# A change to a kernel

A Trainium2 kernel in raw Bass. Each change is traced through the code before it is run; then its result is given, and at the end why.

## The inputs

From the reference program:

~~~python
D_MODEL = 1024
BATCH = 1
SEQ = 512
DEPTH = 1
DEC_BATCH = 8
DEC_SEQ = 8
PAST_LEN = 1024
PAGE_SIZE = 128
N_META = 16
HA = 4
DQK = 64
DVA = 128
HB = 4
DKB = 128
DVB = 128
CONV_W = 4
CHUNK = 64
QA_W = HA * 2 * DQK
KA_W = HA * 2 * DQK
VA_W = HA * DVA
CONV_DIM = HB * DKB * 2 + HB * DVB
Z_W = HB * DVB
PROJ_W = QA_W + KA_W + VA_W + CONV_DIM + Z_W + 2 * HB
MIX_W = HA * DVA + HB * DVB
HP = 8
NK = 128
N_EXPERTS = NK * NK
DPK = 256
PEER_TOPK = 16
PEER_BLOCK = 128
Q_BLOCK = 128
EPS = 1e-6
kernel_name = 'hymba_diffattn_gdn_peer_step'
_drawn_inputs = setup_inputs
def setup_inputs(seed: int = 0) -> dict:
    key = jax.random.key(seed)
    ks = jax.random.split(key, 32)
    f32 = jnp.float32
    def nrm(k, shape, s):
        return jax.random.normal(k, shape, f32) * s
    n_pages = PAST_LEN // PAGE_SIZE
    n_used = DEC_BATCH * n_pages
    n_pool = n_used + (n_used + 3) // 4
    page_table = jax.random.permutation(ks[6], n_pool)[:n_used].reshape(DEC_BATCH, n_pages).astype(jnp.int32)
    a_log = jnp.log(jax.random.uniform(ks[16], (DEPTH, HB), f32, 1.0, 16.0))
    dt = jnp.exp(jax.random.uniform(ks[17], (DEPTH, HB), f32, math.log(1e-3), math.log(1e-1)))
    dt_bias = dt + jnp.log(-jnp.expm1(-dt))
    return {
        'x_prompt': nrm(ks[0], (BATCH, SEQ, D_MODEL), 1.0),
        'x_sample': nrm(ks[1], (DEC_BATCH, DEC_SEQ, D_MODEL), 1.0),
        'cache_k': nrm(ks[2], (DEPTH, n_pool, PAGE_SIZE, HA, 2 * DQK), 1.0),
        'cache_v': nrm(ks[3], (DEPTH, n_pool, PAGE_SIZE, HA, DVA), 1.0),
        'state_ssm': nrm(ks[4], (DEPTH, DEC_BATCH, HB, DVB, DKB), 0.1),
        'state_conv': nrm(ks[5], (DEPTH, DEC_BATCH, CONV_W - 1, CONV_DIM), 1.0),
        'page_table': page_table,
        'meta_tokens': nrm(ks[7], (N_META, D_MODEL), 1.0),
        'norm1': 1.0 + nrm(ks[8], (DEPTH, D_MODEL), 0.05),
        'w_in': nrm(ks[9], (DEPTH, D_MODEL, PROJ_W), D_MODEL ** -0.5),
        'conv_w': nrm(ks[10], (DEPTH, CONV_W, CONV_DIM), CONV_W ** -0.5),
        'q_norm': 1.0 + nrm(ks[11], (DEPTH, DQK), 0.05),
        'k_norm': 1.0 + nrm(ks[12], (DEPTH, DQK), 0.05),
        'lam_q1': nrm(ks[13], (DEPTH, DQK), 0.1),
        'lam_k1': nrm(ks[14], (DEPTH, DQK), 0.1),
        'lam_q2': nrm(ks[15], (DEPTH, DQK), 0.1),
        'lam_k2': nrm(ks[18], (DEPTH, DQK), 0.1),
        'attn_subln': 1.0 + nrm(ks[19], (DEPTH, DVA), 0.05),
        'a_log': a_log,
        'dt_bias': dt_bias,
        'gdn_norm': 1.0 + nrm(ks[20], (DEPTH, DVB), 0.05),
        'w_out': nrm(ks[21], (DEPTH, MIX_W, D_MODEL), MIX_W ** -0.5),
        'norm2': 1.0 + nrm(ks[22], (DEPTH, D_MODEL), 0.05),
        'peer_wq': nrm(ks[23], (DEPTH, D_MODEL, HP * DPK), D_MODEL ** -0.5),
        'peer_keys': nrm(ks[24], (DEPTH, HP, 2, NK, DPK // 2), (DPK // 2) ** -0.5),
        'peer_u': nrm(ks[25], (DEPTH, N_EXPERTS, D_MODEL), D_MODEL ** -0.5),
        'peer_v': nrm(ks[26], (DEPTH, N_EXPERTS, D_MODEL), 0.3),
    }
def setup_inputs(seed=0):
    import zlib
    import numpy as np
    out = dict(_drawn_inputs(seed))
    spreads = {}
    factors = {'lam_q2': 4.916}
    for name, (base, spread) in spreads.items():
        noise = np.random.default_rng([zlib.crc32(name.encode()), seed]).standard_normal(out[name].shape)
        drawn = base * np.exp(spread * noise) if base else spread * noise
        out[name] = __import__('jax').numpy.asarray(drawn.astype(out[name].dtype))
    for name, factor in factors.items():
        out[name] = (out[name] * factor).astype(out[name].dtype)
    return out
~~~

## The kernel

This version passes the check below. Parts that the changes do not touch are left out, as marked.

~~~python
from contextlib import ExitStack
import numpy as np
import concourse.bass as bass
from concourse import mybir
from concourse.alu_op_type import AluOpType as ALU
F32 = mybir.dt.float32
I32 = mybir.dt.int32
U32 = mybir.dt.uint32
U16 = mybir.dt.uint16
ACT = mybir.ActivationFunctionType
AX = mybir.AxisListType
D = 1024
KC = D // 128
SEQ, META = 512, 16
NPOS = META + SEQ
DB, DS = 8, 8
NSAMP = DB * DS
PAST, PAGE = 1024, 128
NPG = PAST // PAGE
NH = 4
DQ = 64
HD = 128
HW = NH * HD
# ... lines 24 to 27 left out
NT = PT + 1
MROW = NSAMP
LAST = NSAMP + META
TOK = PT * 128 + LAST
# ... lines 32 to 35 left out
HP, NK, TOPK = 8, 128, 16
# ... lines 37 to 54 left out
LAST_OF = [max(n for n, unit in enumerate(UNITS) if unit[2] == v) for v in range(len(VISITS))]
# ... lines 56 to 58 left out
QK = [("k", PT), ("q", PT)] + [("k", t) for t in range(PT)] + [("q", t) for t in range(PT)]
# ... lines 60 to 73 stand in the diff
def tables():
# ... lines 75 to 117 left out
def columns(table):
    out, at = {}, 0
# ... lines 120 to 124 left out
STAY_AT, NSTAY = columns(STAY)
EARLY_AT, NEARLY = columns(EARLY)
# ... lines 127 to 143 left out
def early_at(k):
    return -5000.0 + k
def unit_len(n):
    return 6.9 if n < 4 else 10.4 if n < 15 else 12.1 if n < LATE else 9.0
def unit_at(n):
# ... lines 149 to 152 left out
    if n < LATE:
        return early_at(169.4 + 12.1 * (n - 15))
# ... lines 155 to 157 left out
def conv_at(m):
# ... lines 159 to 165 stand in the diff
        return route_at(0, 7.5)
    if u < 2:
        return early_at((49.55, 54.9)[u])
    n = QK_UNIT[u] + (2 if QK[u][0] == "k" else 1)
    return after(n, -0.05 if u == NT + 1 else -0.1)
# ... lines 171 to 177 stand in the diff
    return SLOTS * (n - 1) + (74 if n < PT else 66) + 1.05 * k
# ... lines 179 to 182 left out
def hybrid_step(nc: bass.Bass, i, o, stay_table, early_table, past_table):
    ctx = ExitStack()
    with ctx:
# ... lines 186 to 193 left out
        def sem(name):
            return nc.alloc_semaphore(name)
# ... lines 196 to 205 left out
        hres = keep("hres", [128, 2, D])
# ... lines 207 to 217 left out
        def st(name, rows=128, width=None):
            at, w = STAY_AT[name]
# ... lines 220 to 226 left out
        R = stage({"zone": ([128, 2, ZONE], F32), "rT": ([128, KC, 128], F32)})
        keep("room", [128, 2 * ZONE + KC * 128])
        F = stage({
            "early": ([128, NEARLY], F32), "xin": ([128, 2, D], F32), "gain1": ([128, KC], F32), "sS": ([128, NH, DB, HD], F32), "oT": ([128, 2, NH, NSAMP], F32),
            "cs": ([128, 3, HW], F32), "bss": ([128, 8], F32), "bms": ([128, 8], F32), "brs": ([128, 8], F32),
            "ss": ([128, NT], F32), "ms": ([128, NT], F32),
            "small": ([128, 4 * DQ + 2 * NH], F32), "ba": ([128, NT, 2 * NH], F32), "ta": ([128, NT, NH], F32), "tb": ([128, NT, NH], F32), "tc": ([128, NT, NH], F32),
            "gw": ([NSAMP, DB, NH], F32), "bias_past": ([128, PAST], F32), "pages": ([1, DB * NPG], I32),
# ... lines 235 to 263 left out
        bias_new = F["oT"][:, :, :, :].rearrange("p a h r -> p (a h r)")[:, 0:NPAIR * NSAMP]
        Qd = qt[:, :, :].rearrange("p h r -> p (h r)")[:, 0:NH * 96].rearrange("p (h c) -> p h c", h=NH)
        osamp = R["zone"][:, :, 8 * HW:9 * HW]
        baT = R["rT"][0:2 * NH, :, :].rearrange("p k r -> p (k r)")[:, 0:TOK]
# ... lines 268 to 278 stand in the diff
        def ea(name, rows=128, width=None):
            at, w = EARLY_AT[name]
            return F["early"][0:rows, at:at + (width or w)]
        bank = [ctx.enter_context(nc.psum_tensor(f"bank{b}", [128, 512], F32)) for b in range(8)]
# ... lines 283 to 290 left out
        s_vecs = sem("history_and_vectors_loaded")
        s_set = sem("buffers_set")
        s_ss = sem("token_squares_summed")
# ... lines 294 to 312 left out
        s_vst = sem("v_stored")
# ... lines 314 to 320 stand in the diff
        s_bss = sem("gdn_squares_summed")
# ... lines 322 to 326 left out
        s_bac = sem("small_columns_copied")
        s_bad = sem("small_columns_added")
# ... lines 329 to 419 left out
        def keys_half(part):
            return R["zone"][:, part % 2, KC * HW:ZONE].rearrange("p (s n) -> p s n", s=4)
        def load_of(p, values, half, seq):
            return 8 * p + 4 * values + 2 * half + seq
        def cache_quarter(k):
# ... lines 425 to 432 stand in the diff
        s_e = sem("scores_exp")
# ... lines 434 to 446 left out
        s_ds = sem("sample_scores")
        s_dadd = sem("sample_scores_biased")
# ... lines 449 to 451 left out
        s_dwc = sem("sample_weights_copied")
        s_dpv = sem("sample_values_weighted")
# ... lines 454 to 498 left out
        with nc.Block() as block:
            @block.sync
            def _(sp):
# ... lines 502 to 508 stand in the diff
                            sp.dma_start(xin[n][0:NSAMP], i["x_sample"].rearrange("b s d -> (b s) d")).then_inc(s_x[n], 16)
                            sp.dma_start(xin[n][MROW:LAST], i["meta_tokens"]).then_inc(s_x[n], 16)
                def tables_loads():
                    yield early_at(0.1)
# ... lines 513 to 523 stand in the diff
                        sp.wait_ge(s_dpv, NPAIR)
# ... lines 525 to 535 left out
                def conv_inputs():
                    for m in range(3 * NT):
# ... lines 538 to 541 left out
                        if n == 0:
                            if m:
                                sp.wait_ge(s_conv, 3 * (m - 1) + 1)
                            sp.dma_start(cw, i["conv_w"][0:1, :, ch].broadcast_to([128, CONV_W, HW])).then_inc(s_cw, 16)
                        yield conv_at(m) - 8
# ... lines 547 to 553 stand in the diff
                        else:
                            sp.wait_ge(s_vecs, 112)
                        b = conv_buffer[m]
                        if t == PT:
                            for j in range(CONV_W):
                                sp.dma_start(cv[b][0:NSAMP, j, :], samp_rows[:, j:j + DS, ch]).then_inc(s_cv[b], 16)
                            sp.dma_start(cv[b][MROW:LAST, :, :], taps(0, META, ch)).then_inc(s_cv[b], 16)
                        else:
                            sp.dma_start(cv[b][:, :, :], taps(META + 128 * t, 128, ch)).then_inc(s_cv[b], 16)
                def spills(m):
# ... lines 564 to 569 left out
                    sp.dma_start(kqv_sp[ORDER[n]][:, HW * HOME[sec]:HW * HOME[sec] + HW], F["cs"][:, m % 3, :]).then_inc(s_spill[m % 3], 16)
# ... lines 571 to 579 left out
                def k_store(u):
                    yield after(QK_UNIT[u], 4)
                    sp.wait_ge(s_qkn, 2 * (u + 1))
                    for r, rows, prompt, first in out_rows(QK[u][1]):
                        dst = (o["k_prompt"][0, 0] if prompt else o["k_sample"][0].rearrange("b s h d -> (b s) h d")).rearrange("r h d -> r (h d)")
                        sp.dma_start(dst[first:first + rows, :], F["qkn"][r:r + rows, u % 2, :]).then_inc(s_kst[u % 2], 16)
# ... lines 586 to 622 left out
                def route_loads(n):
                    for part in range(6):
# ... lines 625 to 637 left out
                        else:
                            sp.dma_start(R["zone"][:, part % 2, :], i["w_route"][part - 2]).then_inc(s_wr[part % 2], 16)
                def residual_load(n):
                    yield route_at(n, -1)
                    if n < PT:
                        sp.wait_ge(s_wt, NH * (n + 1))
                        sp.dma_start(G["S"][:, 0, 0:D], i["x_prompt"][0, 128 * n:128 * n + 128, :]).then_inc(s_x2, 16)
                    else:
                        sp.wait_ge(s_wt, NH * PT)
                        sp.wait_ge(s_h2, 2 * PT)
# ... lines 648 to 659 stand in the diff
                        for seq in range(2):
                            k = load_of(p, 0, half, seq)
                            pages = []
# ... lines 663 to 672 stand in the diff
                    yield SLOTS * t + slots(t) + 2.6
                    sp.wait_ge(s_yo, 2 * (t + 1))
                    if t < PT:
                        sp.dma_start(o["y_prompt"][0, 128 * t:128 * t + 128, :], hres[:, t % 2, :]).then_inc(s_yst, 16)
                    else:
                        sp.dma_start(o["y_sample"].rearrange("b s d -> (b s) d"), hres[0:NSAMP, t % 2, :]).then_inc(s_yst, 16)
# ... lines 679 to 691 left out
            def _(pool):
# ... lines 693 to 699 left out
                for sec in range(3):
                    pool.dma_start(pre[0:PRE_PROMPT, sec * HW:(sec + 1) * HW], zrow).then_inc(s_vecs, 16)
                pool.dma_start(samp_rows[:, 0:CONV_W - 1, :], i["state_conv"][0]).then_inc(s_vecs, 16)
                pool.dma_start(F["pages"][:, :], i["page_table"].rearrange("b g -> (b g)").rearrange("(a n) -> a n", a=1)).then_inc(s_vecs, 16)
                pool.dma_start(F["gains"][:, :], i["gains"][0:1, :].broadcast_to([128, 2 * DQ + HD])).then_inc(s_gain, 16)
# ... lines 705 to 711 stand in the diff
                    nc.gpsimd.tensor_tensor(F["rstd"][0:rows, t:t + 1], F["ms"][0:rows, t:t + 1], minus_half[0:rows, 0:1], ALU.pow).then_inc(s_rstd, 1)
# ... lines 713 to 733 left out
                def gdn_rstd(u):
                    yield gdn_out_at(u, 2.5)
                    rows = OUT_ROWS[ORDER[u]]
                    pool.wait_ge(s_oms, u + 1)
# ... lines 738 to 744 stand in the diff
                            k = load_of(p, 1, half, seq)
                            pages = []
# ... lines 747 to 755 stand in the diff
                def sample_out_rstd():
                    yield past_at(NPAIR, 3)
                    pool.wait_ge(s_ams, 1)
                    nc.gpsimd.tensor_tensor(F["prs"][:, :], F["pms"][:, :], minus_half[:, 0:NH], ALU.pow).then_inc(s_ars, 1)
                def clear_state():
                    yield past_at(NPAIR - 1, 20)
                    pool.wait_ge(s_dw, NPAIR)
# ... lines 763 to 780 left out
                for m, (t, n) in enumerate(ALL):
# ... lines 782 to 789 left out
                    elif m >= RING:
                        pool.wait_ge(s_vd, m - RING + 1 - added_before(m - RING))
                    nc.gpsimd.indirect_dma_start(uv[:, m % RING, :], None, i["peer_uv"], bass.IndirectOffsetOnAxis(ap=eidx[:, t % 2, n:n + 1], axis=0)).then_inc(s_uv[m % RING], 16)
            @block.scalar
# ... lines 794 to 800 stand in the diff
                        if n == 4:
# ... lines 802 to 816 stand in the diff
                    b, k = entry_bank("unit", n)
# ... lines 818 to 823 left out
                    if g < 4:
# ... lines 825 to 829 left out
                        if g < 3:
                            nc.scalar.activation(F["raw"][0:rows, c % 2, :], ps[0:rows, :], ACT.Copy, scale=rstd).then_inc(s_bank[b], 1)
                            act.wait_ge(s_bank[b], k + 1)
                            for row, rr, dram in pre_rows(t):
                                c0 = g * HW
                                act.dma_start(dram[..., c0:c0 + HW], F["raw"][row:row + rr, c % 2, :]).then_inc(s_raw[c % 2], 16)
                        else:
                            nc.scalar.activation(F["raw"][0:rows, c % 2, :], ps[0:rows, :], ACT.Silu, scale=rstd).then_inc(s_bank[b], 1)
                    elif g == 4:
                        if t < PT:
                            act.wait_ge(s_dpv, NPAIR)
# ... lines 841 to 845 left out
                        if t == PT:
                            act.dma_start(vmeta[:, :], vtok[MROW:LAST, t, :]).then_inc(s_vmeta, 16)
                    else:
                        u = QK_UNIT.index(n)
                        if u < 2:
                            act.wait_ge(s_ss, 1)
# ... lines 852 to 855 left out
                        nc.scalar.activation(F["qkn"][0:rows, u % 2, :], ps[0:rows, :], ACT.Copy, scale=rstd).then_inc(s_bank[b], 1)
# ... lines 857 to 862 left out
                        nc.scalar.activation(F["raw"][0:rows, u % 2, :], F["qkn"][0:rows, u % 2, :], ACT.Square).then_inc(s_sq8, 1)
                def turn_copy(u):
# ... lines 865 to 870 left out
                    if kind == "k":
                        if t < PT:
                            act.wait_ge(s_ds, 2 * NPAIR)
                            act.wait_ge(s_dpv, NPAIR)
# ... lines 875 to 877 left out
                    elif t == 0:
                        act.wait_ge(s_ds, 2 * NPAIR)
                        parts = [(qt[:, :, :], 0, 128)]
                    else:
                        if t + 1 == PT:
                            act.wait_ge(s_qst, 32)
                        parts = [(F["qst"][:, (t + 1) % 2, :].rearrange("p (h r) -> p h r", h=NH), 0, 128)]
                    for dst, r, n in parts:
# ... lines 886 to 899 stand in the diff
                    for t in range(NT):
# ... lines 901 to 914 stand in the diff
                    nc.scalar.activation(eG[:, 0:64], bank[5][:, 0:64], ACT.Exp)
                    nc.scalar.activation(eG[0:LAST, 64:72], bank[5][0:LAST, 64:72], ACT.Exp)
                    nc.scalar.activation(eG[:, 72:112], bank[5][:, 72:112], ACT.Exp).then_inc(s_gatea, 1)
                def conv_silu(m):
                    sec, n = divmod(m, NT)
                    rows = ROWS[ORDER[n]]
# ... lines 921 to 926 stand in the diff
                    if m < 2 * NT:
# ... lines 928 to 935 stand in the diff
                        for h in range(NH):
                            cols, k = slice(h * HD, (h + 1) * HD), NH * (m % 2) + h
                            ins = nc.scalar.activation(F["qst"][0:rows, m % 2, cols], dst[:, cols], ACT.Square, accum_out=F["bss"][0:rows, k:k + 1])
                        ins.then_inc(s_bss, 1)
                def gdn(u):
# ... lines 941 to 947 left out
                    else:
                        act.wait_ge(s_ss, NT)
# ... lines 950 to 1009 left out
                def attention_head(n, h):
# ... lines 1011 to 1014 left out
                    for a in range(2):
                        S = G["S"][:, u % 2, a * NPOS:a * NPOS + META + nk]
                        nc.scalar.activation(S, S, ACT.Exp, bias=G["nm"][:, u % 2, a:a + 1], accum_out=G["Z"][:, u % 2, a:a + 1]).then_inc(s_e, 1)
# ... lines 1018 to 1023 left out
                def attention_squares(n):
# ... lines 1025 to 1028 left out
                    for h in range(NH):
                        cols = slice(h * HD, (h + 1) * HD)
                        nc.scalar.activation(xn2[0:rows, n % 2, cols], bank[6][0:rows, cols], ACT.Square, accum_out=G["ass"][0:rows, h:h + 1]).then_inc(s_ass, 1)
                def spread_queries(p):
                    yield past_at(p - 1, 5) if p else early_at(57.5)
                    if p:
                        act.wait_ge(s_ds, 2 * p)
# ... lines 1036 to 1043 left out
                def past_weights(p):
# ... lines 1045 to 1058 stand in the diff
                    nc.scalar.activation(osamp[:, p % 2, :], bank[7][:, :], ACT.Copy).then_inc(s_doc, 1)
                def sample_out_squares():
                    yield past_at(NPAIR, 1)
                    act.wait_ge(s_dot, NPAIR // 2)
                    act.wait_ge(s_set, 5)
                    for h in range(NH):
                        cols = slice(h * HD, (h + 1) * HD)
                        nc.scalar.activation(osamp[NSAMP:128, 0, cols], bank[6][NSAMP:128, cols], ACT.Square, accum_out=F["pss"][NSAMP:128, h:h + 1]).then_inc(s_ass, 1)
# ... lines 1067 to 1078 left out
                def residual_square(n):
# ... lines 1080 to 1082 left out
                    nc.scalar.activation(xn2[:, n % 2, :], hres[:, n % 2, :], ACT.Square, accum_out=G["ss2"][:, n:n + 1]).then_inc(s_ss, 1)
# ... lines 1084 to 1094 left out
                def query_copy(n, g):
# ... lines 1096 to 1107 left out
                    r0, rows, at = (0, 128, g) if n < PT else (64 * (g // 2), 64, g % 2)
# ... lines 1109 to 1129 left out
                for m, (t, n) in enumerate(ALL):
                    advance(work, m + WEIGH)
                    cols, eye = (128, st("ident")) if t < PT else (NSAMP, st("ident_twice"))
                    at = slice(m % 8, m % 8 + 1)
                    act.wait_ge(s_h, m + 1)
                    nc.scalar.activation(G["gel"][:, at], G["h"][:, at], ACT.Gelu).then_inc(s_dg, 1)
# ... lines 1136 to 1138 left out
                    nc.scalar.activation(G["ew"][:, at], G["gel"][:, at], ACT.Copy, scale=gate[:, t % 2, n:n + 1]).then_inc(s_dg, 1)
# ... lines 1140 to 1145 left out
                    nc.scalar.activation(G["diag"][:, d % DIAGS, 0:cols], eye, ACT.Copy, scale=G["ew"][:, at]).then_inc(s_dg, 1)
            @block.vector
            def _(dve):
                count = Count(dve)
                def per_head(x, rows):
# ... lines 1151 to 1157 stand in the diff
                            dve.wait_ge(s_xTl[n], 16)
                        else:
# ... lines 1160 to 1166 stand in the diff
                    nc.vector.tensor_scalar(F["ms"][0:rows, t:t + 1], F["ss"][0:rows, t:t + 1], 1.0 / D, EPS, ALU.mult, ALU.add).then_inc(s_ms, 1)
                def gates():
                    yield early_at(26)
                    dve.wait_ge(s_gain, 16)
                    count.done(nc.vector.tensor_scalar(F["gain_q"][:, :], F["gain_q"][:, :], DQ ** -0.5, None, ALU.mult), s_gate)
                    yield early_at(50)
                    dve.wait_ge(s_vecs, 112)
# ... lines 1174 to 1184 stand in the diff
                    count.done(nc.vector.tensor_scalar(lam[:, 0:1], lam[:, 0:1], -LAM_INIT, None, ALU.add), s_gate)
# ... lines 1186 to 1199 stand in the diff
                    count.done(nc.vector.tensor_tensor(g_all[:, :, :], ta[:, :, :], F["nega"][:, :].unsqueeze(1).broadcast_to([128, NT, NH]), ALU.mult), s_gate)
                    count.done(nc.vector.tensor_scalar(tc[:, :, :], beta_all[:, :, :], 1.0, None, ALU.add), s_gate)
# ... lines 1202 to 1208 stand in the diff
                def conv(m):
                    sec, n = divmod(m, NT)
                    rows = ROWS[ORDER[n]]
                    x = cv[conv_buffer[m]][0:rows]
                    yield conv_at(m)
                    dve.wait_ge(s_cv[conv_buffer[m]], 16 * conv_loads(m))
# ... lines 1215 to 1219 left out
                    if m < 2 * NT:
# ... lines 1221 to 1225 left out
                        nc.vector.tensor_scalar(F["bms"][0:rows, r], F["bss"][0:rows, r], EPS, None, ALU.add).then_inc(s_bms, 1)
# ... lines 1227 to 1233 left out
                def qk_norm(u):
# ... lines 1235 to 1245 left out
                    qkn = F["qkn"][0:rows, r, :].rearrange("p (a d) -> p a d", d=DQ)
# ... lines 1247 to 1391 left out
                def past_bias(p):
# ... lines 1393 to 1397 left out
                    for half in range(2):
                        cols = slice(512 * half, 512 * half + 512)
# ... lines 1400 to 1420 left out
                def residual(n):
# ... lines 1422 to 1426 left out
                    for half in range(2):
                        dve.wait_ge(s_yp, 2 * n + half + 1)
                        cols = slice(512 * half, 512 * half + 512)
# ... lines 1430 to 1438 left out
                def choose(n, heads):
# ... lines 1440 to 1505 left out
                    at = slice(TOPK * heads[0], TOPK * (heads[-1] + 1))
# ... lines 1507 to 1522 left out
                def output(t):
# ... lines 1524 to 1527 left out
                    for half in range(2):
                        cols = slice(512 * half, 512 * half + 512)
# ... lines 1530 to 1540 left out
                for m, (t, n) in enumerate(ALL):
# ... lines 1542 to 1545 left out
                    nc.vector.tensor_tensor_reduce(out=uv[:, m % RING, 0:D], in0=uv[:, m % RING, 0:D], in1=xn2[:, t % 2, :], scale=1.0, scalar=0.0,
                                                   op0=ALU.mult, op1=ALU.add, accum_out=G["h"][:, m % 8:m % 8 + 1]).then_inc(s_h, 1)
                advance(work, NEVER - 1)
            @block.tensor
            def _(pe):
                def unit(n):
# ... lines 1552 to 1554 left out
                    for part in range(4):
# ... lines 1556 to 1563 left out
                        for kk in (2 * part, 2 * part + 1):
# ... lines 1565 to 1571 stand in the diff
                    for kk in range(0, KC, 2):
                        for r in range(2):
                            nc.tensor.matmul(bank[2][32 * r:32 * r + 2 * NH, :], lhsT=F["wba"][:, kk + r, :], rhs=F["xnT"][:, 0:KC * SEQ].rearrange("p (t k r) -> p t k r", t=PT, k=KC)[:, :, kk + r, :], start=kk == 0, stop=kk == KC - 2)
# ... lines 1575 to 1581 stand in the diff
                        ins = nc.tensor.transpose(bank[6][0:rows, 2 * NH * t:2 * NH * t + 2 * NH], baT[:, 128 * t:128 * t + rows], st("ident", 2 * NH, 2 * NH))
                    ins.then_inc(s_bap, 1)
                def turn(u):
# ... lines 1585 to 1589 left out
                    for h in range(NH):
# ... lines 1591 to 1600 stand in the diff
                    nc.tensor.matmul(bank[5][:, 16:32], lhsT=ea("after_prompt"), rhs=g, start=True, stop=True)
                    for n in range(2):
                        nc.tensor.matmul(bank[5][:, 32 + 16 * n:48 + 16 * n], lhsT=ea("chunk_rows")[:, 128 * n:128 * n + 128], rhs=g, start=True, stop=True)
                    nc.tensor.matmul(bank[5][0:LAST, 64:68], lhsT=ea("upto_last", LAST, LAST), rhs=last, start=True, stop=True)
# ... lines 1605 to 1608 left out
                def gdn(u):
# ... lines 1610 to 1649 left out
                    for h in range(NH):
                        at = (h % 2) * 256
# ... lines 1652 to 1759 left out
                def attention_head(n, h):
# ... lines 1761 to 1769 left out
                    if h == 0 and n == 0:
                        for kind, k in (("unit", V0), ("turn", 0), ("turn", 2), ("turn", NT + 1)):
                            b, at = entry_bank(kind, k)
                            pe.wait_ge(s_bank[b], at + 1)
# ... lines 1774 to 1799 left out
                def past(p):
                    for half in range(2):
                        yield past_at(p, (0, 4)[half])
                        pe.wait_ge(s_keys[half], 16 + 128 * (p + 1))
                        if half == 0:
# ... lines 1805 to 1811 stand in the diff
                                ins = nc.tensor.matmul(bank[2 + half][32 * h:32 * h + 32, :].rearrange("p (g k) -> p g k", g=4), lhsT=Qd[:, h, 32 * seq:32 * seq + 32],
                                                       rhs=cache_quarter(load_of(p, 0, half, seq))[:, :, h * PAGE:(h + 1) * PAGE], start=seq == 0, stop=seq == 1)
                        if half:
                            for seq in range(2):
# ... lines 1816 to 1832 stand in the diff
                    pe.wait_ge(s_vals, 256 * (p + 1))
                    for g in range(4):
                        for half in range(2):
                            for seq in range(2):
                                at = 64 * (4 * half + g) + 32 * seq
                                r0 = 64 * half + 32 * seq
                                nc.tensor.matmul(bank[7][r0:r0 + 32, :], lhsT=past_wT[:, at:at + 32], rhs=cache_quarter(load_of(p, 1, half, seq))[:, g, :], start=g == 0, stop=half == 0 and g == 3)
                    for seq in range(2):
                        r0 = 64 + 32 * seq
# ... lines 1842 to 1848 stand in the diff
                            for odd in range(2):
                                at = 128 * odd + 32 * h
                                ins = nc.tensor.matmul(bank[6][r0:r0 + 32, h * HD:(h + 1) * HD], lhsT=ea("pick")[:, at:at + 32], rhs=osamp[:, odd, h * HD:(h + 1) * HD], start=odd == 0, stop=odd == 1)
# ... lines 1852 to 1872 left out
                                ins = nc.tensor.matmul(bank[6 + half][:, :], lhsT=R["rT"][:, k, :], rhs=weights_half(half)[:, k, :], start=k == 0, stop=k == KC - 1)
# ... lines 1874 to 1887 left out
                            ins = nc.tensor.transpose(bank[4 + half][:, k * 128:(k + 1) * 128], R["rT"][:, 4 * half + k, :], st("ident"))
# ... lines 1889 to 1901 left out
                            ins = nc.tensor.matmul(bank[6 + g % 2][:, 128 * s:128 * s + 128], lhsT=weights_half(g)[:, k, 128 * s:128 * s + 128], rhs=R["rT"][:, k, :],
                                                   start=k == 0, stop=k == KC - 1)
# ... lines 1904 to 1977 left out
~~~

## The check

Each version is built for the chip and then run in the instruction-level simulator with its race detector on. The run must end, and the outputs must be finite and agree with the reference within bounds. A version can fail by a data race, a semaphore race, a deadlock, NaN or inf, wrong values, a read of memory that it has not written, or a refusal by the build. The simulator fills memory that was never written with NaN and refuses most reads of bytes that still belong to an earlier tile.

## Change 1, to the kernel above

~~~diff
--- before.py
+++ after.py
@@ -60,14 +60,14 @@
 QK_UNIT = [[n for n, (g, t, _) in enumerate(UNITS) if (g, t) == (5 if kind == "k" else 6, tile)][0] for kind, tile in QK]
 LATE = len(UNITS) - 2
 PIECES = 6
-PAGE_BUFFERS = 6
+PAGE_BUFFERS = 8
 NPAIR = DB // 2
-QUARTERS = 8 * NPAIR
 RING = 8
 DIAGS = 4
 WEIGH, SUM, USED = 0.4, 1.3, 1.5
 NORMED = (9.2, 9.4)
 TURNED = 15.5
+SUMMED = (20.5, 60, 66, 72, 77)
 ZONE = KC * HW + 4 * NK
 FRONT = 11680
 NEVER = 1.0e9
@@ -159,7 +159,7 @@
     return after(C0 + m, 13)
 def gdn_at(u, k):
     if u < 2:
-        return early_at((182, 284)[u] + (2.06, 2.15)[u] * k)
+        return early_at((184, 286)[u] + (2.06, 2.15)[u] * k)
     return SLOTS * (u - 2) + 11.5 + 0.85 * k
 def turn_at(u):
     if u == 2 * NT - 1:
@@ -171,7 +171,7 @@
 def gdn_out_at(u, k):
     return gdn_at(u, (37 if u == 0 else 36) + k)
 def past_at(p, k):
-    return early_at(64 + 26 * p + k)
+    return early_at(66 + 26 * p + k)
 def att_at(n, k):
     return SLOTS * (n - 1) + (50 + 1.1 * k if n < PT else 64 + 0.7 * (k - 16))
 def route_at(n, k):
@@ -268,11 +268,10 @@
         F["lam4"] = F["small"][:, 0:4 * DQ].rearrange("p (n d) -> p n d", n=4)
         F["dtb"], F["nega"] = (F["small"][:, 4 * DQ + NH * n:4 * DQ + NH * (n + 1)] for n in range(2))
         F["gain_q"], F["gain_k"], F["gn"] = F["gains"][:, 0:DQ], F["gains"][:, DQ:2 * DQ], F["gains"][:, 2 * DQ:]
-        squares = [F[name][:, :, :].rearrange("p a n -> p (a n)") for name in ("qkn", "qst")]
         zrow = F["qst"][0:PRE_PROMPT, 0, :]
-        xin = [F["xin"][:, 0, :], F["xin"][:, 1, :], hres[:, 0, :], hres[:, 1, :], R["zone"][:, 0, 0:D]]
-        cv = [x.rearrange("p a (j n) -> p (a j) n", j=2) for x in (F["xin"][:, :, :], hres[:, :, :], R["zone"][:, 0, 0:2 * D].rearrange("p (a n) -> p a n", a=2), R["zone"][:, 1, 0:2 * D].rearrange("p (a n) -> p a n", a=2))]
-        conv_buffer = [m % 4 if m <= 2 * NT else (m + 1) % 2 for m in range(3 * NT)]
+        xin = [F["xin"][:, 0, :], hres[:, 0, :], hres[:, 1, :], R["rT"][:, :, :].rearrange("p k r -> p (k r)"), F["cs"][:, 0:2, :].rearrange("p a n -> p (a n)")]
+        cv = [x.rearrange("p a (j n) -> p (a j) n", j=2) for x in (F["xin"][:, :, :], hres[:, :, :])]
+        conv_buffer = [m % 2 for m in range(3 * NT)]
         cw = F["taps"][:, :, :]
         sST = hres[:, 0, :].rearrange("p (b v) -> p b v", b=DB)
         kdw = hres[0:NSAMP, 1, :].rearrange("p (b k) -> p b k", b=DB)
@@ -314,7 +313,7 @@
         s_vmeta = sem("v_meta_moved")
         s_gate = sem("gate_steps_dve")
         s_gatea = sem("gate_steps_act")
-        s_cv = [sem(f"conv_rows_loaded{r}") for r in range(4)]
+        s_cv = [sem(f"conv_rows_loaded{r}") for r in range(2)]
         s_cw = sem("conv_weights_loaded")
         s_conv = sem("conv_steps")
         s_cs = sem("conv_silu")
@@ -425,8 +424,9 @@
             b = k % PAGE_BUFFERS
             if b < 2:
                 return F["sS"][:, 2 * b:2 * b + 2, :, :].rearrange("p h b k -> p (h b k)").rearrange("p (g n) -> p g n", g=4)
-            if b < 4:
-                return R["zone"][:, b - 2, 4 * HW:8 * HW].rearrange("p (g n) -> p g n", g=4)
+            if b in (2, 3, 6, 7):
+                at = 4 * HW * (b < 4)
+                return R["zone"][:, b % 2, at:at + 4 * HW].rearrange("p (g n) -> p g n", g=4)
             return vtok[:, 0:PT, :] if b == 4 else kT[:, :, META:NPOS]
         s_sc = sem("scores")
         s_sadd = sem("scores_biased")
@@ -502,7 +502,7 @@
                 quarter_k = KC // 4 * HW
                 def x_loads():
                     for n, t in enumerate(ORDER):
-                        yield early_at(1.0 if n == 0 else 26 + 6 * n)
+                        yield early_at((1.0, 42, 48, 53, 58)[n])
                         if t < PT:
                             sp.dma_start(xin[n], i["x_prompt"][0, 128 * t:128 * t + 128, :]).then_inc(s_x[n], 16)
                         else:
@@ -513,11 +513,11 @@
                     sp.dma_start(F["gain1"][:, :], i["norm1_turned"]).then_inc(s_ident, 16)
                     yield early_at(0.12)
                     sp.dma_start(st("ident"), stay_table[:, 0:128]).then_inc(s_ident, 16)
-                    yield early_at(33)
+                    yield early_at(54)
                     sp.dma_start(F["wba"][:, :, :], i["w_ba"]).then_inc(s_tables, 16)
-                    yield early_at(34.5)
+                    yield early_at(56)
                     sp.dma_start(stay[:, 128:], stay_table[:, 128:]).then_inc(s_tables, 16)
-                    yield early_at(35.5)
+                    yield early_at(59)
                     sp.dma_start(F["early"][:, :], early_table).then_inc(s_tables, 16)
                     for h in range(NH):
                         yield past_at(NPAIR, 1 + 3 * h)
@@ -547,7 +547,7 @@
                         if conv_before(m):
                             sp.wait_ge(s_cs, conv_before(m))
                         else:
-                            sp.wait_ge(s_ss, (2, 4, NT, NT)[m])
+                            sp.wait_ge(s_ss, (1, 3)[m])
                         sp.wait_ge(s_raw[m % 2], 16 * raw_count(m))
                         if n:
                             sp.wait_ge(s_raw[(m - 1) % 2], 16 * raw_count(m - 1))
@@ -648,12 +648,12 @@
                         for r in range(2):
                             sp.dma_start(G["S"][NSAMP * r:NSAMP * r + NSAMP, 0, 0:D], i["x_sample"].rearrange("b s d -> (b s) d")).then_inc(s_x2, 16)
                 def past_biases():
-                    yield early_at(38)
+                    yield early_at(46)
                     sp.dma_start(bias_past[:, :], past_table[:, 0:PAST]).then_inc(s_pg, 16)
                     sp.dma_start(bias_new, past_table[:, PAST:]).then_inc(s_pg, 16)
                 def key_loads(p):
                     for half in range(2):
-                        yield (past_at(p - 1, (4.2, 21.5)[half]) if p else early_at(40 + half))
+                        yield past_at(p - 1, 5 + 2 * half) if p else early_at(38.5 + half)
                         if p == 0:
                             sp.wait_ge(s_vecs, 112)
                             sp.wait_ge(s_xnT, 2)
@@ -663,10 +663,8 @@
                             for g in range(4):
                                 n = (2 * p + seq) * NPG + 4 * half + g
                                 pages.append(sp.value_load(F["pages"][0:1, n:n + 1], min_val=0, max_val=i["cache_kT"].shape[0] - 1))
-                            if p and half == 0:
-                                sp.wait_ge(s_ds, 2 * p)
-                            elif p:
-                                sp.wait_ge(s_dpv, p)
+                            if p:
+                                sp.wait_ge(s_ds, 2 * (p - 1) + half + 1)
                             for g in range(4):
                                 sp.dma_start(cache_quarter(k)[:, g, :], i["cache_kT"][bass.ds(pages[g], 1)].rearrange("g p n -> (g p) n")).then_inc(s_keys[half], 16)
                 def store(t):
@@ -705,7 +703,7 @@
                 pool.dma_start(F["small"][:, :], i["small"][0:1, :].broadcast_to([128, 4 * DQ + 2 * NH])).then_inc(s_vecs, 16)
                 pool.dma_start(ga[:, :], i["attn_subln"][0:1, :].broadcast_to([128, HD])).then_inc(s_vecs, 16)
                 def x_rstd(n):
-                    yield early_at(21.2 if n == 0 else 38.2 + 5 * n)
+                    yield early_at(SUMMED[n] + 0.6)
                     t = ORDER[n]
                     rows = ROWS[t]
                     pool.wait_ge(s_ms, n + 1)
@@ -738,7 +736,7 @@
                     nc.gpsimd.tensor_tensor(ors[0:rows, :], oms[0:rows, :], minus_half[0:rows, 0:NH], ALU.pow).then_inc(s_ors, 1)
                 def value_loads(p):
                     for half in range(2):
-                        yield past_at(p, 2.3) if half else past_at(p - 1, 21.6) if p else early_at(42)
+                        yield past_at(p - 1, 27 + half) if p else early_at(42 + 9 * half)
                         if p == 0 and half == 0:
                             pool.wait_ge(s_vecs, 112)
                         for seq in range(2):
@@ -747,9 +745,7 @@
                             for g in range(4):
                                 n = (2 * p + seq) * NPG + 4 * half + g
                                 pages.append(pool.value_load(F["pages"][0:1, n:n + 1], min_val=0, max_val=i["cache_v"].shape[0] - 1))
-                            if half:
-                                pool.wait_ge(s_ds, 2 * p + 1)
-                            elif p:
+                            if p:
                                 pool.wait_ge(s_dpv, p)
                             for g in range(4):
                                 pool.dma_start(cache_quarter(k)[:, g, :], i["cache_v"][bass.ds(pages[g], 1)].rearrange("g p n -> (g p) n")).then_inc(s_vals, 16)
@@ -794,7 +790,7 @@
             def _(act):
                 def xT_loads():
                     for n, t in enumerate(ORDER):
-                        yield early_at((0, 0.1, 29, 30, 31)[n])
+                        yield early_at((0, 28.9, 42, 46, 50)[n])
                         first, many = KC * 128 * t, KC * ROWS[t]
                         if n == 1:
                             act.wait_ge(s_w[5], 16)
@@ -802,15 +798,13 @@
                             act.wait_ge(s_ident, 32)
                         act.dma_start(F["xnT"][:, first:first + many], i["x_turned"][:, first:first + many]).then_inc(s_xTl[n] if n < 4 else s_ident, 16)
                 def x_squares(n):
-                    yield early_at(20.5 if n == 0 else 37.5 + 5 * n)
+                    yield early_at(SUMMED[n])
                     t = ORDER[n]
                     rows = ROWS[t]
                     act.wait_ge(s_x[n], 32 if t == PT else 16)
                     if n:
                         act.wait_ge(s_ss, n)
-                    if n == 1:
-                        act.wait_ge(s_vecs, 112)
-                    nc.scalar.activation(squares[n > 0][0:rows, :], xin[n][0:rows], ACT.Square, accum_out=F["ss"][0:rows, t:t + 1]).then_inc(s_ss, 1)
+                    nc.scalar.activation(xin[n][0:rows], xin[n][0:rows], ACT.Square, accum_out=F["ss"][0:rows, t:t + 1]).then_inc(s_ss, 1)
                 def unit_copy(n):
                     g, t, _ = UNITS[n]
                     rows = ROWS[t]
@@ -886,14 +880,15 @@
                         ins = nc.scalar.activation(dst, src[:, :, r:r + n], ACT.Copy)
                     ins.then_inc(s_bank[b], 1)
                 def gates():
-                    yield early_at(52)
+                    yield early_at(60.5)
                     act.wait_ge(s_gate, 3)
                     nc.scalar.activation(lam[:, 2:4], lam[:, 0:2], ACT.Exp).then_inc(s_gatea, 1)
-                    yield early_at(56)
+                    yield past_at(0, 15)
                     act.wait_ge(s_bap, 1)
+                    act.wait_ge(s_ss, NT)
                     nc.scalar.activation(baT[:, 0:SEQ], bank[2][32:32 + 2 * NH, :], ACT.Copy).then_inc(s_bac, 1)
                     nc.scalar.activation(baT[:, SEQ:TOK], bank[3][32:32 + 2 * NH, 0:LAST], ACT.Copy).then_inc(s_bac, 1)
-                    yield early_at(68)
+                    yield past_at(0, 24.5)
                     act.wait_ge(s_bap, 2)
                     act.wait_ge(s_set, 2)
                     act.wait_ge(s_rstd, NT)
@@ -901,14 +896,14 @@
                         rows = ROWS[t]
                         ins = nc.scalar.activation(F["ba"][0:rows, t, :], bank[6][0:rows, 2 * NH * t:2 * NH * (t + 1)], ACT.Copy, scale=F["rstd"][0:rows, t:t + 1])
                     ins.then_inc(s_bac, 1)
-                    yield early_at(73)
+                    yield past_at(1, 2)
                     act.wait_ge(s_gate, 12)
                     nc.scalar.activation(beta_all[:, :, :], F["ba"][:, :, 0:NH], ACT.Exp, scale=-1.0).then_inc(s_gatea, 1)
                     nc.scalar.activation(F["nega"][:, :], F["nega"][:, :], ACT.Exp).then_inc(s_gatea, 1)
                     nc.scalar.activation(F["tb"][:, :, :], F["tb"][:, :, :], ACT.Exp, scale=-1.0).then_inc(s_gatea, 1)
                     act.wait_ge(s_gatea, 4)
                     nc.scalar.activation(F["tb"][:, :, :], F["tb"][:, :, :], ACT.Ln, bias=1.0).then_inc(s_gatea, 1)
-                    yield early_at(87)
+                    yield past_at(1, 23)
                     act.wait_ge(s_bap, 3)
                     nc.scalar.activation(nG[:, 0:16], bank[5][:, 0:16], ACT.Copy, scale=-1.0)
                     nc.scalar.activation(nG[0:LAST, 64:68], bank[5][0:LAST, 64:68], ACT.Copy, scale=-1.0)
@@ -921,6 +916,8 @@
                     dst = F["cs"][0:rows, m % 3, :] if n else kqv[0:rows, HOME[sec], :, :].rearrange("p h d -> p (h d)")
                     yield conv_at(m) + 4.5
                     act.wait_ge(s_conv, 3 * (m + 1))
+                    if m == 1:
+                        act.wait_ge(s_ss, NT)
                     if n and spill_count(m) > 1:
                         act.wait_ge(s_spill[m % 3], 16 * (spill_count(m) - 1))
                     nc.scalar.activation(dst, cv[conv_buffer[m]][0:rows, 0, :], ACT.Silu).then_inc(s_cs, 1)
@@ -928,8 +925,6 @@
                         yield conv_at(m) + 5.2
                         act.wait_ge(s_cs, m + 1)
                         act.wait_ge(s_vecs, 112)
-                        if m == 0:
-                            act.wait_ge(s_ss, NT)
                         if m >= 2:
                             act.wait_ge(s_bss, m - 1)
                             act.wait_ge(s_bms, m - 1)
@@ -1045,14 +1040,14 @@
                     yield past_at(p, 9)
                     act.wait_ge(s_dadd, 4 * (p + 1))
                     nc.scalar.activation(past_S, past_S, ACT.Exp, bias=past_dm, accum_out=past_dZ).then_inc(s_de, 1)
-                    yield past_at(p, 17)
+                    yield past_at(p, 18.5)
                     act.wait_ge(s_dw, p + 1)
                     if p:
                         act.wait_ge(s_dpv, p)
                     nc.scalar.activation(past_wT, bank[5][:, :], ACT.Copy).then_inc(s_dwc, 1)
                     nc.scalar.activation(past_wTn[0:NSAMP, :], bank[6][0:NSAMP, 0:64], ACT.Copy).then_inc(s_dwc, 1)
                 def past_out(p):
-                    yield past_at(p, 24)
+                    yield past_at(p, 25)
                     act.wait_ge(s_dpv, p + 1)
                     if p >= 2:
                         act.wait_ge(s_dot, 1)
@@ -1151,7 +1146,7 @@
                     return x.unsqueeze(2).broadcast_to([rows, NH, HD])
                 def xT_gains():
                     for n, t in enumerate(ORDER):
-                        yield early_at((1, 30, 41.2, 41.4, 41.6)[n])
+                        yield early_at((1, 38, 55, 62, 70)[n])
                         if n == 0:
                             dve.wait_ge(s_ident, 32)
                         if n < 4:
@@ -1160,7 +1155,7 @@
                             dve.wait_ge(s_ident, 48)
                         nc.vector.tensor_tensor(xT(t), xT(t), F["gain1"][:, :].unsqueeze(2).broadcast_to([128, KC, ROWS[t]]), ALU.mult).then_inc(s_xnT, 1)
                 def x_mean(n):
-                    yield early_at(21 if n == 0 else 38 + 5 * n)
+                    yield early_at(SUMMED[n] + 0.4)
                     t = ORDER[n]
                     rows = ROWS[t]
                     dve.wait_ge(s_ss, n + 1)
@@ -1174,11 +1169,7 @@
                     for n in range(2):
                         count.inc(nc.vector.tensor_tensor_reduce(out=F["lam4"][:, 2 * n, :], in0=F["lam4"][:, 2 * n, :], in1=F["lam4"][:, 2 * n + 1, :], scale=1.0, scalar=0.0,
                                                                  op0=ALU.mult, op1=ALU.add, accum_out=lam[:, n:n + 1]), s_gate)
-                    yield early_at(56.5)
-                    for n, (cols, b, many) in enumerate(((slice(0, SEQ), 2, SEQ), (slice(SEQ, TOK), 3, LAST))):
-                        dve.wait_ge(s_bac, n + 1)
-                        nc.vector.tensor_tensor(baT[:, cols], baT[:, cols], bank[b][0:2 * NH, 0:many], ALU.add).then_inc(s_bad, 1)
-                    yield early_at(61)
+                    yield past_at(0, 8.6)
                     dve.wait_ge(s_tables, 48)
                     dve.wait_ge(s_gatea, 1)
                     count.done(nc.vector.tensor_tensor(lam[:, 0:1], lam[:, 3:4], lam[:, 2:3], ALU.subtract), s_gate)
@@ -1186,14 +1177,18 @@
                     count.done(nc.vector.tensor_scalar(ga[:, :], ga[:, :], 1.0 - LAM_INIT, None, ALU.mult), s_gate)
                     count.done(nc.vector.tensor_scalar(sgn[:, 0:1], ea("second"), lam[:, 0:1], None, ALU.mult), s_gate)
                     count.done(nc.vector.tensor_tensor(sgn[:, 0:1], sgn[:, 0:1], ea("first"), ALU.add), s_gate)
-                    yield early_at(72)
+                    yield past_at(0, 15.5)
+                    for n, (cols, b, many) in enumerate(((slice(0, SEQ), 2, SEQ), (slice(SEQ, TOK), 3, LAST))):
+                        dve.wait_ge(s_bac, n + 1)
+                        nc.vector.tensor_tensor(baT[:, cols], baT[:, cols], bank[b][0:2 * NH, 0:many], ALU.add).then_inc(s_bad, 1)
+                    yield past_at(0, 25)
                     dve.wait_ge(s_bac, 3)
                     ba, ta, tb, tc = F["ba"], F["ta"], F["tb"], F["tc"]
                     count.done(nc.vector.tensor_tensor(ta[:, :, :], ba[:, :, NH:2 * NH], F["dtb"][:, :].unsqueeze(1).broadcast_to([128, NT, NH]), ALU.add), s_gate)
                     count.done(nc.vector.tensor_scalar(tb[:, :, :], ta[:, :, :], -1.0, None, ALU.mult), s_gate)
                     count.done(nc.vector.tensor_tensor(tb[:, :, :], tb[:, :, :], ta[:, :, :], ALU.max), s_gate)
                     count.done(nc.vector.tensor_scalar(ta[:, :, :], ta[:, :, :], 0.0, None, ALU.max), s_gate)
-                    yield early_at(77)
+                    yield past_at(1, 5.5)
                     dve.wait_ge(s_gatea, 5)
                     count.done(nc.vector.tensor_tensor(ta[:, :, :], ta[:, :, :], tb[:, :, :], ALU.add), s_gate)
                     count.done(nc.vector.tensor_scalar(F["nega"][:, :], F["nega"][:, :], -1.0, None, ALU.mult), s_gate)
@@ -1202,7 +1197,7 @@
                     count.done(nc.vector.reciprocal(beta_all[:, :, :], tc[:, :, :]), s_gate)
                     count.inc(nc.vector.tensor_tensor(F["gw"][:, :, :], g_all[0:NSAMP, PT, :].unsqueeze(1).broadcast_to([NSAMP, DB, NH]),
                                                       ea("seq_rows", NSAMP).unsqueeze(2).broadcast_to([NSAMP, DB, NH]), ALU.mult), s_gate)
-                    yield early_at(90)
+                    yield past_at(1, 25)
                     dve.wait_ge(s_gatea, 6)
                     count.inc(nc.vector.tensor_tensor(bG[:, 0:PT, :], beta_all[:, 0:PT, :], eG[:, 0:16].rearrange("p (t h) -> p t h", h=NH), ALU.mult), s_gate)
                     count.inc(nc.vector.tensor_tensor(bG[0:LAST, PT, :], beta_all[0:LAST, PT, :], eG[0:LAST, 64:68], ALU.mult), s_gate)
@@ -1565,7 +1560,8 @@
                             ins = nc.tensor.matmul(bank[b][0:rows, :], lhsT=xT(t)[:, kk, :], rhs=F["w"][:, piece % PIECES, kk % 2, :], start=kk == 0, stop=kk == KC - 1)
                         ins.then_inc(s_proj, 1)
                 def small_columns():
-                    yield early_at(49.7)
+                    yield past_at(0, 12.5)
+                    pe.wait_ge(s_dadd, 3)
                     pe.wait_ge(s_tables, 48)
                     pe.wait_ge(s_ident, 32)
                     pe.wait_ge(s_xnT, NT)
@@ -1575,7 +1571,8 @@
                         for r in range(2):
                             ins = nc.tensor.matmul(bank[3][32 * r:32 * r + 2 * NH, 0:LAST], lhsT=F["wba"][:, kk + r, :], rhs=xT(PT)[:, kk + r, :], start=kk == 0, stop=kk == KC - 2)
                     ins.then_inc(s_bap, 1)
-                    yield early_at(66)
+                    yield past_at(0, 21.5)
+                    pe.wait_ge(s_dwc, 2)
                     pe.wait_ge(s_bad, 2)
                     for t in range(NT):
                         rows = ROWS[t]
@@ -1591,10 +1588,10 @@
                         ins = nc.tensor.transpose(bank[b][:, h * rows:(h + 1) * rows], F["qkn"][0:rows, u % 2, h * HD:(h + 1) * HD], st("ident", rows, rows))
                     ins.then_inc(s_qkT_ps, 1)
                 def decay_totals():
-                    yield past_at(0, 21.5)
+                    yield past_at(1, 21.5)
                     pe.wait_ge(s_gate, 18)
                     pe.wait_ge(s_tables, 48)
-                    pe.wait_ge(s_dwc, 2)
+                    pe.wait_ge(s_dwc, 4)
                     g = g_all[:, 0:PT, :].rearrange("p t h -> p (t h)")
                     last = g_all[0:LAST, PT, :]
                     nc.tensor.matmul(bank[5][:, 0:16], lhsT=st("upto_prompt"), rhs=g, start=True, stop=True)
@@ -1805,7 +1802,6 @@
                             pe.wait_ge(s_qd, 4 * (p + 1))
                             if p:
                                 pe.wait_ge(s_dadd, 4 * p)
-                            else:
                                 pe.wait_ge(s_bad, 2)
                         for seq in range(2):
                             for h in range(NH):
@@ -1816,17 +1812,17 @@
                                 for h in range(NH):
                                     ins = nc.tensor.matmul(bank[4][32 * h:32 * h + 32, 0:NSAMP], lhsT=Qd[:, h, 32 * seq:32 * seq + 32], rhs=kT[:, h, NPOS:TOK], start=seq == 0, stop=seq == 1)
                         ins.then_inc(s_ds, 1)
-                    yield past_at(p, 15)
+                    yield past_at(p, 16.5)
                     pe.wait_ge(s_dn, 3 * (p + 1))
                     if p:
                         pe.wait_ge(s_dwc, 2 * p)
+                        pe.wait_ge(s_bac, 3)
+                    if p >= 2:
                         pe.wait_ge(s_gatea, 6)
-                    else:
-                        pe.wait_ge(s_bac, 3)
                     for g in range(NPG):
                         nc.tensor.matmul(bank[5][:, 64 * g:64 * g + 64], lhsT=past_S[:, g * PAGE:(g + 1) * PAGE], rhs=past_fold, start=True, stop=True)
                     nc.tensor.matmul(bank[6][0:NSAMP, 0:64], lhsT=past_S[:, PAST:], rhs=past_fold, start=True, stop=True).then_inc(s_dw, 1)
-                    yield past_at(p, 19.5)
+                    yield past_at(p, 21)
                     pe.wait_ge(s_dwc, 2 * (p + 1))
                     if p:
                         pe.wait_ge(s_doc, p)
@@ -1842,7 +1838,7 @@
                         ins = nc.tensor.matmul(bank[7][r0:r0 + 32, :], lhsT=past_wTn[0:NSAMP, 32 * seq:32 * seq + 32], rhs=vtok[0:NSAMP, PT, :], start=False, stop=True)
                     ins.then_inc(s_dpv, 1)
                     if p % 2:
-                        yield past_at(p, 26.2)
+                        yield past_at(p, 27.2)
                         pe.wait_ge(s_doc, p + 1)
                         r0 = NSAMP + 32 * (p // 2)
                         for h in range(NH):
~~~

### Trace

1. Hunks in order.
   - Constants: `PAGE_BUFFERS` goes from 6 to 8, `QUARTERS` goes, `SUMMED` is new.
   - Times: `gdn_at` and `past_at` move 2 later.
   - Aliases: `squares` goes. `xin[1..4]` become hres 0, hres 1, rT and cs 0:2. `cv` shrinks to two buffers and `conv_buffer` is `m % 2`. `s_cv` has two semaphores.
   - `cache_quarter`: b = 6, 7 take zone columns 0:4*HW.
   - SP: x and table load times, the `s_ss` wait of conv inputs, key load waits.
   - Pool: rstd times, value load waits.
   - ACT: in-place squares, gates moved with an `s_ss` wait, the `s_ss` wait moved to `m == 1` in `conv_silu`.
   - DVE: gates moved, the `s_bad` block placed after lam.
   - PE: small columns move into past(0), decay totals into past(1), with the waits on banks 2, 3, 5 and 6 rearranged.

2. Page buffers. `load_of` gives 8p+4·values+2·half+seq, so keys always take b=0..3 and values b=4..7. b=2,3 give `at`=2048 (2048:4096 of zone 0 and 1). b=6,7 give `at`=0 (0:2048). osamp is 4096:4608. No two overlap. b=4 is vtok 0:PT and b=5 is kT META:NPOS, away from the PT columns that past(p) reads at NPOS:TOK.

3. Key reuse. Load p half 0 waits `s_ds` at 2p-1, half 1 at 2p. For p=1 these are 1 and 2. PE increments `s_ds` after each half, and half h reads only quarters 2h and 2h+1. p=3 waits 5 and 6. Each wait covers exactly its own readers, and each earlier `s_keys[half]` total was consumed first, so increments of different pairs cannot mix.

4. Value reuse. Could half 1 of p=0 overwrite something, now that `s_ds` is not awaited? Its target is zone 0:2048. The old tenants there were xin[4], cv[2] and cv[3], and all three are gone. The page-table read follows half 0's `pool.wait_ge(s_vecs, 112)` on the same queue. For p≥1 both halves wait `s_dpv` at p, after which all value matmuls of p-1 are complete. `s_vals` needs 256(p+1): 16 DMAs of 16 per pair, which matches. vtok and kT are reclaimed by V and K copies only after `s_dpv` reaches NPAIR. The route-load waits on zone are left out.

5. In-place squares. Input and output are the same bytes of one ACTIVATE, after `s_x[n]`. The `s_vecs` wait protected zrow in qst from a scratch write, and no square writes qst now. `conv_silu` still waits `s_vecs` before its qst squares.

6. Conv loads over xin. m=0 fills both halves of F["xin"]. xin[0] lies in half 0 and half 1 no longer holds an x tile, so `s_ss` ≥ 1 is enough. m=1 fills hres, which held xin[1] and xin[2], and `s_ss` ≥ 3 covers them. Squares are chained by `act.wait_ge(s_ss, n)`, so 3 means the squares of xin[0], xin[1] and xin[2]. Later m depend on `conv_before(m)` and `conv_loads(m)`, whose bodies are left out. Only their use with `conv_buffer` is visible.

7. cs and rT as x tiles. xin[4] is cs slots 0 and 1. The first conv output in cs is m=1, since m=0 has n=0 and writes kqv. It waits `s_ss` ≥ NT, and m=2, 3 follow on ACT. xin[3] is all 1024 columns of rT, overlapping baT (columns 0:592 of 8 partitions). ACT writes baT after `act.wait_ge(s_ss, NT)`, so both the DMA and the square of xin[3] are complete.

8. Banks 2 and 3. Past(0) no longer waits `s_bad`. Scores p=0 are written first, then small columns wait `s_dadd` ≥ 3. Do three increments cover the reads of both banks? The DVE body is partly left out. It loops over two halves and totals 4 per pair, with bank 4 also to be read, so three additions before a last step fit. ACT copies and DVE adds follow, and PE enters p=1 with `pe.wait_ge(s_bad, 2)`. `s_bad` = 2 implies both `s_bac` copies. Bank 3 in p=1 half 1 follows that wait.

9. Bank 6. Past weights of p=0 write 0:64, and ACT reads them and raises `s_dwc` to 2. The ba transposes wait for that and `s_bad` 2. ACT scales them out for `s_bac` 3, which PE awaits at p=1 before bank 6 is written again. The sample output into bank 6 comes at p=1, later on PE.

10. Bank 5. p=1 waits `s_dwc` 2. Decay totals wait `s_dwc` 4, so the p=1 content has been copied. p=2 waits `s_gatea` 6, after the Exp copies. past_fold for p=0 is used at 16.5, after small columns on PE waited `s_tables` 48.

11. s_gate counts. The moved block increments only `s_bad`, so numbering holds: 3 after the lam reductions, 8 after sgn, 12 after the second ta, then ta, nega, g_all, tc, reciprocal, gw give 18. Waits 3, 12 and 18 match.

12. Is there a cycle? In pair-0 time: DVE dadd before 9, lam at 8.6 (needs ACT at early 60.5, that is before 66), PE 12.5, ACT 15, DVE 15.5, PE 16.5, ACT 18.5, PE 21, PE 21.5, ACT 24.5, DVE 25. Pair 1: ACT 2, DVE 5.5, ACT 18.5, PE 21.5, ACT 23, DVE 25. Each wait names an earlier entry. The last x square is at 77, which is past_at(0, 11), before ACT 15. Its rstd at 77.6 precedes ACT 24.5. The last xT gain at 70 precedes PE 12.5 (78.5).

13. Unit copies need their tile's rstd. From `unit_at(15)`=169.4 and lengths 10.4 and 6.9, unit 4 starts near 55 and ends near 65, while squares stand at 60, 66, 72 and 77. With at most one new tile per unit, each square precedes its copy on ACT. The UNITS order is left out. The first four units ending by 55 must be on the PT tile for this to hold, which agrees with both PT turns coming at 49.55 and 54.9.

14. Key loads of p=0 wait `s_xnT` 2, fed by DVE at 38, which needs the ACT load at 28.9 behind `s_w[5]`. That is earlier than SP 38.5, so nothing circular forms.

15. Removed names. `squares` has no printed use left. `QUARTERS` also has none printed, and a left-out use cannot be excluded.

16. Weighing. No printed line shows an unordered access or a cycle. The riskiest new access is small columns over banks 2 and 3 in the middle of pair 0, closed by `pe.wait_ge(s_dadd, 3)` before and `pe.wait_ge(s_bad, 2)` after. Next is xin[4] in cs, closed by `act.wait_ge(s_ss, NT)` at m=1. The remaining risk is a queue-order deadlock or a stale wait in left-out lines. The forecast is that the version passes.

Verdict before the run: it passes the check (chance of passing: 77 in 100).

### Result

The version passed the check. It also gave the right result on a Trainium2 chip.

## Why change 1 passed

A near version deadlocked:

~~~text
DeadlockException: Deadlock detected!
simulate(): machine quiescent with 11 timeline(s) still parked — deadlock:
  Core 0: DVE waits for ACT, ACT waits for DVE.
  Core 0: DVE is stuck at I-9723 (TensorTensor, kernel.py:1202): gate_steps_act (Sem141) is 5 and must be >= 6. ACT I-4901 (Activation, kernel.py:912) would add 1, but comes 29 instructions after I-4864, where ACT is stuck.
  Core 0: ACT is stuck at I-4864 (Activation, kernel.py:1042): sample_scores_biased (Sem215) is 7 and must be >= 8. DVE I-9730 (TensorReduce, kernel.py:1400) would add 1, but comes 5 instructions after I-9723, where DVE is stuck; 8 more instructions would add to it.
[cut]
~~~

From that version to this one:

~~~diff
--- before.py
+++ after.py
@@ -1198,5 +1198,5 @@
                     count.inc(nc.vector.tensor_tensor(F["gw"][:, :, :], g_all[0:NSAMP, PT, :].unsqueeze(1).broadcast_to([NSAMP, DB, NH]),
                                                       ea("seq_rows", NSAMP).unsqueeze(2).broadcast_to([NSAMP, DB, NH]), ALU.mult), s_gate)
-                    yield early_at(90)
+                    yield past_at(1, 25)
                     dve.wait_ge(s_gatea, 6)
                     count.inc(nc.vector.tensor_tensor(bG[:, 0:PT, :], beta_all[:, 0:PT, :], eG[:, 0:16].rearrange("p (t h) -> p t h", h=NH), ALU.mult), s_gate)
~~~

The placement of the last DVE gate block, `yield past_at(1, 25)` before `dve.wait_ge(s_gatea, 6)`, is decisive.

The change moves PE's `decay_totals` to `past_at(1, 21.5)` and ACT's sixth gate step to `past_at(1, 23)`. With `early_at(66 + 26 * p + k)` these are 113.5 and 115. ACT must first pass `past_weights(1)` at 101, which waits `act.wait_ge(s_dadd, 4 * (p + 1))`, that is 8.

The near version kept `yield early_at(90)`. The previous DVE gate yield is `past_at(1, 5.5)` = 97.5, so 90 had already passed and the wait followed that block directly. The message shows the result. DVE stands at `gate_steps_act` 5, needing 6. ACT stands at `sample_scores_biased` 7, needing 8. The increment of each lies behind the wait of the other, on in-order queues.

With `past_at(1, 25)` = 117, DVE issues the eighth biased-scores step first. ACT passes 101 and reaches the exponentials at 115, and only then does DVE need the sixth. The kernel before the change kept 90 safely because its ACT step stood at 87, ahead of `past_weights(1)` at 99. The rule comes from the code and the message.

The trace in hindsight. The forecast was right. Step 12 decided it: its pair 1 order "ACT 23, DVE 25" holds the deciding line. It is incomplete, since it never lists ACT's wait for `s_dadd` 8 at `past_at(1, 9)`, the other half of the cycle that the near version met. Step 16 put the main risk in banks 2 and 3.

Recounts agree: `s_gate` 3, 8, 12, 18; `s_vals` 256 per pair; `baT` 592 columns; unit 4 at 169.4 - 11 × 10.4 = 55.0.

Steps 6, 8, 13 and 15 rested on left-out lines. Step 8 guessed which reads three `s_dadd` steps cover, and step 13 the order of units. The pass settles the doubt about a queue-order deadlock and about a stale `QUARTERS` use.

To carry over. When a producer step is moved later in a time-sorted queue schedule, compare each consumer's blocking wait with every wait the producer's queue must pass first, and check whether the consumer's own queue feeds one of them. A yield time smaller than the same generator's previous one gives no delay.
